# Re-timing of the second mixer's attention pipeline: when probability-value products, transposes, output splitting and the early output projection are issued

A Trainium2 kernel in Tile, reviewed for correctness before it was run.

## The reference

~~~python
import math
import jax, jax.numpy as jnp
from jax import lax
import numpy as np
D_MODEL = 1024
BATCH = 1
SEQ = 512
DEPTH = 2
HEAD_DIM = 64
A_GROUPS = ((128, 1), (512, 4), (2048, 16))
A_HEADS_PER_GROUP = 4
A_HEADS = A_HEADS_PER_GROUP * len(A_GROUPS)
A_WIDTH = A_HEADS * HEAD_DIM
B_HEADS = D_MODEL // HEAD_DIM
B_WIDTH = B_HEADS * HEAD_DIM
N_A = DEPTH // 2
N_B = DEPTH - N_A
D_FF = 2816
CONV_W = 3
ROPE_DIM = HEAD_DIM // 4
ROPE_THETA = 500000.0
BLK = 128
EPS = 1e-6
NEG = -1e30
kernel_name = "yoco_dilated_fox_convffn_trunk"
def rms_norm(x, g):
    x32 = x.astype(jnp.float32)
    y = x32 * lax.rsqrt(jnp.mean(x32 * x32, axis=-1, keepdims=True) + EPS)
    return (y * g.astype(jnp.float32)).astype(x.dtype)
def rope_tables(T):
    pos = jnp.arange(T, dtype=jnp.float32)
    inv = ROPE_THETA ** (-jnp.arange(0, ROPE_DIM, 2, dtype=jnp.float32) / ROPE_DIM)
    ang = pos[:, None] * inv[None, :]
    return jnp.cos(ang), jnp.sin(ang)
def apply_rope(t, cos, sin):
    half = ROPE_DIM // 2
    c = cos[None, :, None, :].astype(t.dtype)
    s = sin[None, :, None, :].astype(t.dtype)
    x1 = t[..., :half]
    x2 = t[..., half:ROPE_DIM]
    return jnp.concatenate([x1 * c - x2 * s, x2 * c + x1 * s, t[..., ROPE_DIM:]], axis=-1)
def banded_attention(q, k, v, n_back):
    N, L, H, D = q.shape
    nb = L // BLK
    qb = q.reshape(N, nb, BLK, H, D)
    kb = k.reshape(N, nb, BLK, H, D)
    vb = v.reshape(N, nb, BLK, H, D)
    def with_prev(t):
        prev = jnp.pad(t[:, :-1], ((0, 0), (1, 0), (0, 0), (0, 0), (0, 0)))
        return jnp.concatenate([prev, t], axis=2)
    kc, vc = with_prev(kb), with_prev(vb)
    s = jnp.einsum('nbqhd,nbkhd->nbhqk', qb, kc).astype(jnp.float32) * (D ** -0.5)
    rel = (jnp.arange(BLK)[:, None] + BLK) - jnp.arange(2 * BLK)[None, :]
    band = (rel >= 0) & (rel <= n_back)
    has_prev = (jnp.arange(nb)[:, None, None] > 0) | (jnp.arange(2 * BLK)[None, None, :] >= BLK)
    mask = band[None] & has_prev
    s = jnp.where(mask[None, :, None], s, NEG)
    m = jnp.max(s, axis=-1, keepdims=True)
    p = jnp.exp(s - m)
    l = jnp.sum(p, axis=-1, keepdims=True)
    o = jnp.einsum('nbhqk,nbkhd->nbqhd', (p / l).astype(v.dtype), vc)
    lse = (m + jnp.log(l))[..., 0]
    return o.reshape(N, L, H, D), lse.transpose(0, 1, 3, 2).reshape(N, L, H)
def dilated_mixer(xn, w_qkv, w_o, cos, sin):
    B, T, _ = xn.shape
    qkv = xn @ w_qkv
    q, k, v = jnp.split(qkv, 3, axis=-1)
    q = apply_rope(q.reshape(B, T, A_HEADS, HEAD_DIM), cos, sin)
    k = apply_rope(k.reshape(B, T, A_HEADS, HEAD_DIM), cos, sin)
    v = v.reshape(B, T, A_HEADS, HEAD_DIM)
    G = A_HEADS_PER_GROUP
    outs, lses = [], []
    for g, (window, r) in enumerate(A_GROUPS):
        L = T // r
        Lp = -(-L // BLK) * BLK
        def gather(t):
            t = t[:, :, g * G:(g + 1) * G].reshape(B, L, r, G, HEAD_DIM)
            t = t.transpose(0, 2, 1, 3, 4).reshape(B * r, L, G, HEAD_DIM)
            return jnp.pad(t, ((0, 0), (0, Lp - L), (0, 0), (0, 0)))
        o, lse = banded_attention(gather(q), gather(k), gather(v), window // r)
        o = o[:, :L].reshape(B, r, L, G, HEAD_DIM).transpose(0, 2, 1, 3, 4).reshape(B, T, G, HEAD_DIM)
        lse = lse[:, :L].reshape(B, r, L, G).transpose(0, 2, 1, 3).reshape(B, T, G)
        outs.append(o)
        lses.append(lse)
    alpha = jax.nn.softmax(jnp.stack(lses, axis=0), axis=0)
    o = jnp.concatenate([outs[g] * alpha[g][..., None].astype(outs[g].dtype)
                         for g in range(len(A_GROUPS))], axis=2)
    return o.reshape(B, T, A_WIDTH) @ w_o
def fox_mixer(xn, w_q, w_o, k, v, c):
    B, T, _ = xn.shape
    q = (xn @ w_q).reshape(B, T, B_HEADS, HEAD_DIM)
    c_t = c.transpose(0, 2, 1)
    scale = HEAD_DIM ** -0.5
    outs = []
    for i in range(T // BLK):
        q0, q1 = i * BLK, (i + 1) * BLK
        s = jnp.einsum('bqhd,bkhd->bhqk', q[:, q0:q1], k[:, :q1]).astype(jnp.float32) * scale
        s = s + (c_t[:, :, q0:q1, None] - c_t[:, :, None, :q1])
        causal = jnp.arange(q0, q1)[:, None] >= jnp.arange(q1)[None, :]
        s = jnp.where(causal, s, NEG)
        p = jax.nn.softmax(s, axis=-1).astype(v.dtype)
        outs.append(jnp.einsum('bhqk,bkhd->bqhd', p, v[:, :q1]))
    o = jnp.concatenate(outs, axis=1)
    return o.reshape(B, T, B_WIDTH) @ w_o
def conv_ffn(xn, w_up, cw, cb, w_down):
    a = xn @ w_up
    T = a.shape[1]
    ap = jnp.pad(a, ((0, 0), (CONV_W - 1, 0), (0, 0)))
    a = sum(ap[:, j:j + T] * cw[j] for j in range(CONV_W)) + cb
    gate, val = jnp.split(a, 2, axis=-1)
    return (jax.nn.gelu(gate, approximate=True) * val) @ w_down
def setup_inputs(seed: int = 0) -> dict:
    key = jax.random.key(seed)
    ks = jax.random.split(key, 14)
    def nrm(k, shape, fan_in):
        return jax.random.normal(k, shape, jnp.float32) * fan_in ** -0.5
    return {
        "x": jax.random.normal(ks[0], (BATCH, SEQ, D_MODEL), jnp.float32),
        "norm_gains": 1.0 + 0.05 * jax.random.normal(ks[1], (DEPTH, 4, D_MODEL), jnp.float32),
        "w_qkv_a": nrm(ks[2], (N_A, D_MODEL, 3 * A_WIDTH), D_MODEL),
        "w_o_a": nrm(ks[3], (N_A, A_WIDTH, D_MODEL), A_WIDTH),
        "w_q_b": nrm(ks[4], (N_B, D_MODEL, B_WIDTH), D_MODEL),
        "w_o_b": nrm(ks[5], (N_B, B_WIDTH, D_MODEL), B_WIDTH),
        "kv_norm": 1.0 + 0.05 * jax.random.normal(ks[6], (D_MODEL,), jnp.float32),
        "w_kvf": nrm(ks[7], (D_MODEL, 2 * B_WIDTH + B_HEADS), D_MODEL),
        "b_f": 3.0 + 0.5 * jax.random.normal(ks[8], (B_HEADS,), jnp.float32),
        "w_up": nrm(ks[9], (DEPTH, D_MODEL, 2 * D_FF), D_MODEL),
        "conv_w": nrm(ks[10], (DEPTH, CONV_W, 2 * D_FF), CONV_W),
        "conv_b": 0.01 * jax.random.normal(ks[11], (DEPTH, 2 * D_FF), jnp.float32),
        "w_down": nrm(ks[12], (DEPTH, D_FF, D_MODEL), D_FF),
    }
def reference(x, norm_gains, w_qkv_a, w_o_a, w_q_b, w_o_b, kv_norm, w_kvf, b_f,
              w_up, conv_w, conv_b, w_down):
    B, T, _ = x.shape
    cos, sin = rope_tables(T)
    h = x
    k_sh = v_sh = c_sh = None
    for l in range(DEPTH):
        g = norm_gains[l]
        if l < N_A:
            mix = dilated_mixer(rms_norm(h, g[0]), w_qkv_a[l], w_o_a[l], cos, sin)
        else:
            if l == N_A:
                kvf = rms_norm(h, kv_norm) @ w_kvf
                k_sh = kvf[..., :B_WIDTH].reshape(B, T, B_HEADS, HEAD_DIM)
                v_sh = kvf[..., B_WIDTH:2 * B_WIDTH].reshape(B, T, B_HEADS, HEAD_DIM)
                log_f = jax.nn.log_sigmoid((kvf[..., 2 * B_WIDTH:] + b_f).astype(jnp.float32))
                c_sh = jnp.cumsum(log_f, axis=1)
            j = l - N_A
            mix = fox_mixer(rms_norm(h, g[0]), w_q_b[j], w_o_b[j], k_sh, v_sh, c_sh)
        h = h + rms_norm(mix, g[1])
        f = conv_ffn(rms_norm(h, g[2]), w_up[l], conv_w[l], conv_b[l], w_down[l])
        h = h + rms_norm(f, g[3])
    return h
_drawn_inputs = setup_inputs
def setup_inputs(seed=0):
    import zlib
    import numpy as np
    out = dict(_drawn_inputs(seed))
    spreads = {}
    factors = {'conv_b': 4.734}
    for name, (base, spread) in spreads.items():
        noise = np.random.default_rng([zlib.crc32(name.encode()), seed]).standard_normal(out[name].shape)
        drawn = base * np.exp(spread * noise) if base else spread * noise
        out[name] = __import__('jax').numpy.asarray(drawn.astype(out[name].dtype))
    for name, factor in factors.items():
        out[name] = (out[name] * factor).astype(out[name].dtype)
    return out
~~~

## The kernel before

This version passed the check below.

Parts that the change does not touch are left out, as marked.

~~~python
from contextlib import ExitStack
from itertools import chain
import concourse.bass as bass
import concourse.tile as tile
from concourse import mybir
from concourse.masks import make_identity
from concourse._compat import with_exitstack
F32 = mybir.dt.float32
F32R = mybir.dt.float32r
BF16 = mybir.dt.bfloat16
AF = mybir.ActivationFunctionType
ALU = mybir.AluOpType
D = 1024
T = 512
NB = 4
KD = D // 128
HD = 64
DFF = 2816
NF = DFF // 128
EPS = 1e-6
NEG = -1e30
BIG = 3.0e38
PAIRS = tuple(range(2, 20, 2))
ND = NF // 2
LAST = 3
class Weights:
# ... lines 27 to 32 left out
    def load(self, n):
        while self.n_dma < min(n, len(self.pieces)):
            raw = self.new_raw(self.n_dma)
            for dst, src in self.pieces[self.n_dma](raw):
# ... lines 37 to 83 left out
    def split(self, n):
        while self.n_split < min(n, len(self.pieces)):
            self.high()
            self.low()
# ... lines 88 to 92 left out
def trunk_kernel(ctx, tc, x, norm_gains, w_qkv_a, w_o_a, w_q_b, w_o_b, kv_norm, w_kvf, b_f,
# ... lines 94 to 96 left out
    cst = ctx.enter_context(tc.tile_pool(name="cst", bufs=1))
    p8 = ctx.enter_context(tc.tile_pool(name="p8", bufs=16))
    p4 = ctx.enter_context(tc.tile_pool(name="p4", bufs=10))
    p2 = ctx.enter_context(tc.tile_pool(name="p2", bufs=8))
    sml = ctx.enter_context(tc.tile_pool(name="sml", bufs=6))
    psp = ctx.enter_context(tc.tile_pool(name="psp", bufs=8, space=bass.MemoryType.PSUM))
    def t8(shape, dt=F32, name="t8"):
        return p8.tile(shape, dt, tag="t8", name=name)
    def t4(shape, dt=F32, name="t4"):
        return p4.tile(shape, dt, tag="t4", name=name)
    def t2(shape, dt=F32, name="t2"):
        return p2.tile(shape, dt, tag="t2", name=name)
    def bank(shape, name="bank"):
        return psp.tile(shape, F32, tag="ps", name=name)
    def small(n, name):
        return sml.tile([128, n], F32, tag=name, name=name)
# ... lines 113 to 156 left out
    for hf in range(2):
        for s in range(4):
            add(lambda raw, hf=hf, s=s: [(raw.rearrange("p (k c) -> p k c", k=2),
                                          cols(w_kvf, 2 * s, 2, 1024 + hf * 512, 512))])
            if hf == 1 and s == 0:
                add_cols(w_q_b[0], 0)
        if hf == 0:
# ... lines 164 to 176 left out
    W = Weights(nc, new_raw, lambda: t8([128, 2, 1024], F32R, name="w"), pieces)
    ctx.enter_context(tc.manual_schedule())
    h = cst.tile([128, NB, D], F32, name="h")
# ... lines 180 to 185 left out
    eps_t = cst.tile([128, 1], F32, name="eps_t")
    dve.memset(eps_t, EPS)
    g_row = sml.tile([8, 128], F32, tag="grow", name="g_row", bufs=1)
# ... lines 189 to 204 left out
    act.activation(sml.tile([128, 1], F32, tag="sd", name="warm"), eps_t, AF.Sqrt)
    ident = cst.tile([128, 128], F32, name="ident")
# ... lines 207 to 210 left out
    gcol0 = sml.tile([128, 8], F32, tag="gcol0", name="gcol0", bufs=1)
# ... lines 212 to 220 left out
    mask0 = cst.tile([128, 256], F32, name="mask0")
    mask2 = cst.tile([128, 128], F32, name="mask2")
    pool.memset(mask0, 0.0)
    pool.affine_select(mask0[:, 0:128], mask0[:, 0:128], pattern=[[1, 128]], compare_op=ALU.is_ge,
                       fill=NEG, base=0, channel_multiplier=-1)
    pool.affine_select(mask0[:, 128:256], mask0[:, 128:256], pattern=[[-1, 128]], compare_op=ALU.is_ge,
                       fill=NEG, base=0, channel_multiplier=1)
    same = cst.tile([128, 4], F32, name="same")
    def mm3(o, ah, al, bh, bl, first, last, shared=False):
# ... lines 230 to 304 left out
    ALL, LO, HI = slice(0, 512), slice(0, 256), slice(256, 512)
    class Proj:
# ... lines 307 to 309 left out
        def weight(self, kc):
            while len(self.w) <= kc:
                self.w[len(self.w)] = W.get()
            return self.w[kc]
        def step(self, kc, b, hf):
# ... lines 315 to 319 left out
            mm3(self.banks[b, hf], ah[:, s], al[:, s], w[0][:, H2[hf]], w[1][:, H2[hf]], kc == 0, kc == self.KC - 1)
        def both(self, kc, b):
            if (kc, b) not in self.done:
                self.done.add((kc, b))
                for hf in range(2):
                    self.step(kc, b, hf)
        def finish(self, bd, ahead, hook=None):
            n = self.KC - self.R
            if hook is None:
                for kc in range(n):
                    for b in range(NB):
                        self.both(kc, b)
                    self.w[kc] = None
            else:
                self.weight(n - 1)
                for b in range(NB):
                    if b == 2:
                        hook()
                    for kc in range(n):
                        self.both(kc, b)
            for b in range(NB):
                for hf in range(2):
                    for i in range(self.R):
                        if b == 0 and hf == 0:
                            W.ahead = ahead + self.R - i
                        self.step(n + i, b, hf)
# ... lines 346 to 371 left out
    class SharedBoundary(Boundary):
# ... lines 373 to 376 left out
        def half(self, i, n, hf, o):
            b = self.order[i]
            self.mix.half(b, n, hf, o)
            if (i, n) == (3, 0):
                self.transpose(self.order[1], lambda: self.norm(self.order[2]))
            elif n == 0 and i >= 1:
                self.norm(self.order[i - 1])
            if n == 1:
# ... lines 385 to 418 left out
    class Final:
# ... lines 420 to 425 left out
        def half(self, i, n, hf, o):
            self.mix.half(self.order[i], n, hf, o)
            if n and i != NB - 2:
                self.out(self.order[i])
        def part(self, b, n, o, c0):
# ... lines 431 to 462 left out
    def conv_columns(rows):
# ... lines 464 to 466 left out
        cp = sml.tile([128, 4, 44], F32, tag="conv", name="conv", bufs=1)
# ... lines 468 to 497 left out
    def ffn(l, bd, cp, nxt, gain, ahead):
# ... lines 499 to 527 left out
        XA, XB = [], []
# ... lines 529 to 625 left out
        H = slice(0, 512), slice(512, 1024)
# ... lines 627 to 703 left out
        def down(nxt, ahead):
# ... lines 705 to 742 left out
            for i, b in enumerate(nxt.order):
                if ahead and i < 3:
                    W.split(W.n_split + 1)
                if b >= 2:
# ... lines 747 to 750 left out
                    for bp in range(2):
                        p_1(last[0] - 2 + i, bp)
                    if ahead and i == 1:
                        W.split(W.n_split + 1)
                    continue
                narrow = nxt.narrow and i == NB - 1
                for j in last:
                    p_11(j, b, slice(0, 256) if narrow else slice(0, 512))
# ... lines 759 to 771 left out
        def half_mm(o, w, x, s, start):
            for k in range(4):
                mm3(o, w[:, 0, k, :], w[:, 1, k, :], x[0][:, k, s], x[1][:, k, s], start and k == 0, k == 3, True)
        def up(w, o, kcs):
            wh, wl = (t.rearrange("p (k c) -> p k c", k=8) for t in w)
# ... lines 777 to 820 left out
        for i, p in enumerate(pairs):
# ... lines 822 to 834 left out
            else:
# ... lines 836 to 839 left out
                a.tap(0)
            if n and prev:
                n.take("A21", "A22")
                n.s1()
# ... lines 844 to 857 left out
            p.sum_3()
            if n and prev:
                n.s3()
            if prev:
# ... lines 862 to 869 left out
            p.sum_4()
            if n and prev:
                n.high("S3")
            if prev:
# ... lines 874 to 941 left out
    st0 = sml.tile([128, 4, 8], F32, tag="st0", name="st0", bufs=1)
    st = sml.tile([128, 3, 4, 8], F32, tag="st", name="st", bufs=1)
    xT = new_xT("xa")
    xP = new_xT("xp")
    rt = sml.tile([128, 2, 4], F32, tag="rt", name="rt", bufs=1)
# ... lines 947 to 957 left out
    def factor(g, b):
        return rt[:, min(g, 1), b:b + 1]
    def by_fourth(a, spec="p k (l r) -> p k r l"):
        return a.rearrange(spec, r=4)
# ... lines 962 to 971 left out
    def qk_post(g, b, o):
# ... lines 973 to 976 left out
        tu = t2([128, 2, 8, 16], name="tu")
        rb = 4 * min(g, 1) + b
        c2 = rp[:, rb, None, 0:16].to_broadcast([128, 8, 16])
        s_lo = rp[:, rb, None, 16:24].to_broadcast([128, 8, 8])
# ... lines 981 to 993 left out
    P = {}
    def softmax(g, b, hd, s, mask, p):
        keep = st[:, g, b] if g else st0[:, b]
        dve.tensor_tensor_reduce(p, s, mask, -0.125, BIG, ALU.add, ALU.min, keep[:, hd:hd + 1])
        act.activation(p, p, AF.Exp, bias=keep[:, hd:hd + 1], scale=-1.0, accum_out=keep[:, 4 + hd:5 + hd])
    def scores(g, b):
# ... lines 1000 to 1029 left out
    def p_transpose(g, b):
        if b == 0:
            PT[g] = [t8([128, 4, 4, 128], name=f"PT{g}_{i}") for i in range(2 if g == 0 else 1)]
        for pr in range(len(PT[g])):
            p = P.pop((g, b, pr))
            o = bank([128, 4, 128], name="pT_ps")
            js = [0, 1, 2, 3] if (g or b) else [1, 3]
            pf = p.rearrange("p a c -> p (a c)")
            for j in js:
# ... lines 1039 to 1050 left out
    def factors():
        m, l = st[:, :, :, 0:4], st[:, :, :, 4:8]
        mn = sml.tile([128, 4, 4], F32, tag="f_mn", name="f_mn", bufs=1)
        f = sml.tile([128, 3, 4, 4], F32, tag="f_f", name="f_f", bufs=1)
        w = sml.tile([128, 3, 4, 4], F32, tag="f_w", name="f_w", bufs=1)
        dve.tensor_tensor(mn, m[:, 0], m[:, 1], ALU.min)
        dve.tensor_tensor(mn, mn, m[:, 2], ALU.min)
        dve.tensor_tensor(f, mn[:, None].to_broadcast([128, 3, 4, 4]), m, ALU.subtract)
        act.activation(f, f, AF.Exp)
# ... lines 1060 to 1091 left out
    OT = {}
# ... lines 1093 to 1126 left out
    L = later
# ... lines 1128 to 1269 left out
    gcol = sml.tile([128, 16], F32, tag="gcol", name="gcol", bufs=1)
# ... lines 1271 to 1282 left out
    wfp = sml.tile([128, 8, 48], F32R, tag="wfp", name="wfp", bufs=1)
# ... lines 1284 to 1286 left out
    bfc = sml.tile([16, 1], F32, tag="bfc", name="bfc", bufs=1)
# ... lines 1288 to 1307 left out
    def gates():
# ... lines 1309 to 1319 left out
        dve.tensor_scalar(u, z, -1.0, None, ALU.mult)
        dve.tensor_tensor(u, u, z, ALU.min)
        act.activation(e, u, AF.Exp)
        yield
        dve.tensor_scalar(u, e, 1.0, None, ALU.add)
        dve.scalar_tensor_tensor(e, u, -1.0, e, ALU.add, ALU.subtract)
        dve.tensor_scalar(z, z, 0.0, None, ALU.min)
        lg = t2([16, T], name="lg")
        act.activation(lg, u, AF.Ln)
# ... lines 1329 to 1350 left out
        (act.copy if b % 2 else dve.tensor_copy)(Vt[hf][:, b, :], o)
    down1 = down_sums([(1, j) for j in range(6)], in_two, pool, 1, 0)
    first, second = bd2.order[:2], bd2.order[2:]
    gate = gates()
    banks = {b: bank([128, 512], name="v_ps") for b in bd2.order}
    wv = []
    W.ahead = 1
    for sp_, b in [(sp_, b) for b in bd2.order for sp_ in (0, 2)]:
        if len(wv) < 4:
            wv += [value_weight(), value_weight()]
        for s in (sp_, sp_ + 1):
            values(banks, wv[s], s, (b,))
        if (sp_, b) == (0, first[1]):
            bd2.transpose(second[0], lambda: bd2.norm(second[1]))
        if (sp_, b) == (0, second[0]):
            bd2.transpose(second[1])
            W.ahead = 3
        if b in second:
            W.split(min(W.n_split + 1, W.n_get + W.ahead))
            if sp_ == 2:
                for bb in (first[second.index(b)], b):
                    keep_values(0, bb, banks[bb])
    del wv
    next(down1)
    cks = {}
    def load_ck(j):
        t = t4([128, 2, T], name="ck")
        s = cd[2 * j:2 * j + 2, :]
        sp.dma_start(t, bass.AP(tensor=s.tensor, offset=s.offset, ap=[[0, 128], [T, 2], [1, T]]))
        cks[j] = t
    qT = {}
    qps = {}
    def q_part(j, i):
        if j >= 8:
            return
        if i == 0:
            qps[j] = (bank([128, T], name="q_ps"), [t.rearrange("p (k c) -> p k c", k=8) for t in W.get()])
        o, (wh, wl) = qps[j]
        for kc in (2 * i, 2 * i + 1):
            bh, bl = xs(xTq, kc, ALL)
            mm3(o, wh[:, kc, :], wl[:, kc, :], bh, bl, kc == 0, kc == KD - 1)
    def q_high(j):
        if j >= 8:
            return
        o = qps[j][0]
        qT[j] = t = t8([128, 2, 2, T], F32R, name="qst")
        for hh in range(2):
            own, _ = halves(hh)
            act.copy(t[own, 0, hh], o[own])
    def q_low(j):
        if j >= 8:
            return
        o, t = qps.pop(j)[0], qT[j]
        queue = sp if j else pool
        for c in (slice(0, 256), slice(256, T)) if j == 1 else (ALL,):
            for hh in range(2):
                own, other = halves(hh)
                dve.tensor_tensor(t[other, 0, hh, c], o[own, c], t[own, 0, hh, c].bitcast(F32), ALU.subtract)
            queue.dma_start(t[0:64, 1, :, c].bitcast(F32), t[64:128, 0, :, c].bitcast(F32))
            queue.dma_start(t[64:128, 1, :, c].bitcast(F32), t[0:64, 0, :, c].bitcast(F32))
    cd = tc.dram_tile([16, T], F32, name="cd")
    xTq = [], []
    for c in range(8):
        keys(c)
        for kc in range(2 * c, min(2 * c + 2, KD)):
            if kc % 4 == 0:
                for part, name in zip(xTq, ("xqh", "xql")):
                    part.append(t8([128, 4, T], F32R, name=f"{name}{kc // 4}"))
            bd2.second(xTq, kc)
        if 1 <= c <= 5:
            next(gate)
        if c in (0, 1):
            next(down1)
        if c == 6:
            sp.dma_start(cd, c8)
    cqp = bank([128, 4, 16], name="cq_ps")
    for b in range(4):
        pe.transpose(cqp[:, b, :], c8[:, b * 128:(b + 1) * 128], ident[:16, :16])
    cq = sml.tile([128, 4, 16], F32, tag="cq", name="cq", bufs=1)
    dve.tensor_copy(cq, cqp)
    banks = [bank([128, 512], name="v_ps") for _ in range(4)]
    for s in range(4):
        values(banks, value_weight(), s, range(4))
        next(down1, None)
        if s == 0:
            W.ahead = 2
            q_part(0, 0)
            q_part(0, 1)
            load_ck(0)
        elif s == 1:
            q_part(0, 2)
        elif s == 2:
            q_part(0, 3)
            q_high(0)
            q_low(0)
    for b in range(4):
        keep_values(1, b, banks[b])
    prob = {}
    bia = {}
    def f_bias(j, i):
        n = (i + 1) * 128
        bias = t4([128, 2, T], name="bias")
        for hh in range(2):
            hd = 2 * j + hh
            pool.tensor_scalar(bias[:, hh, :n], cks[j][:, hh, :n], -1.0, cq[:, i, hd:hd + 1], ALU.mult, ALU.add)
        pool.affine_select(bias[:, :, n - 128:n], bias[:, :, n - 128:n], pattern=[[0, 2], [-1, 128]],
                           compare_op=ALU.is_ge, fill=NEG, base=0, channel_multiplier=1)
        bia[j, i] = bias
    def f_scores(j, i):
        n = (i + 1) * 128
        nn = max(n, 256)
        if i < 2:
            o = bank([128, 2, 256], name="s_ps")
            s = [o[:, hh] for hh in range(2)]
        else:
            s = [bank([128, T], name="s_ps") for _ in range(2)]
        for hh in range(2):
            hd = 2 * j + hh
            k = kst[hd // 4][:, hd % 4, :nn]
            for m in range(2):
                pe.matmul(s[hh][:, :nn], qT[j][:, m, hh, i * 128:(i + 1) * 128], k, start=m == 0, stop=m == 1)
        return s
    def f_exp(j, i, s):
        n = (i + 1) * 128
        bias = bia.pop((j, i))
        p = t4([128, 2, T], name="prob")
        nm, ls = small(2, "nm"), small(2, "ls")
        for hh in range(2):
            dve.tensor_tensor_reduce(p[:, hh, :n], s[hh][:, :n], bias[:, hh, :n], -0.125, BIG, ALU.add, ALU.min,
                                     nm[:, hh:hh + 1])
            act.activation(p[:, hh, :n], p[:, hh, :n], AF.Exp, bias=nm[:, hh:hh + 1], scale=-1.0,
                           accum_out=ls[:, hh:hh + 1])
        prob[j, i] = (p, ls)
    def f_norm(j, i):
        n = (i + 1) * 128
        p, ls = prob[j, i]
        rl = small(2, "rl")
        dve.reciprocal(rl, ls)
        for hh in range(2):
            dve.tensor_scalar(p[:, hh, :n], p[:, hh, :n], rl[:, hh:hh + 1], None, ALU.mult)
    pT = {}
    def f_transpose(j, i):
        p, _ = prob.pop((j, i))
        for hh in range(2):
            if i >= 2 or hh == 0:
                o = bank([128, 4, 128], name="pT_ps")
                t = t2([128, 4, 128], name="pT")
            k0 = (i + 1) * hh if i < 2 else 0
            for k in range(i + 1):
                pe.transpose(o[:, k0 + k, :], p[:, hh, k * 128:(k + 1) * 128], ident)
            if i >= 2 or hh == 1:
                act.copy(t[:, :k0 + i + 1], o[:, :k0 + i + 1])
            pT[j, i, hh] = t[:, k0:k0 + i + 1]
    ops = {}
    OTb = {}
    def f_pv(j, i):
        if i == 0:
            ops[j] = bank([128, T], name="o_ps")
        o = ops[j]
        for k in range(i + 1):
            for hh in range(2):
                hd = 2 * j + hh
                pe.matmul(o[64 * hh:64 * hh + 64, i * 128:(i + 1) * 128],
                          Vt[hd // 8][:, k, (hd % 8) * 64:(hd % 8) * 64 + 64], pT[j, i, hh][:, k, :],
                          start=k == 0, stop=k == i)
        del pT[j, i, 0], pT[j, i, 1]
    def f_out_high(j):
        o = ops[j]
        if j % 2 == 0:
            OTb[j // 2] = t8([128, 2, 2, T], F32R, name=f"OTb{j // 2}")
        t = OTb[j // 2]
        act.copy(t[:, 0, j % 2, :], o)
    def f_out_low(j):
        o, t = ops.pop(j), OTb[j // 2]
        dve.tensor_tensor(t[:, 1, j % 2, :], o, t[:, 0, j % 2, :].bitcast(F32), ALU.subtract)
    units = [(j, i) for j in range(8) for i in range(4)]
    po = Proj(8, 4, lambda kc: (OTb[kc // 2][:, 0, kc % 2, :], OTb[kc // 2][:, 1, kc % 2, :]))
    wo = W.n_get + 7
    fill = [(kc, b) for b in range(2) for kc in range(4)]
    W.ahead, W.ahead_dma = 1, 1
    for i in range(3):
        q_part(1, i)
        if i == 0:
            W.split(W.n_get + 1)
    f_bias(0, 0)
    N = len(units)
    pv_next = 0
    down1 = down_sums([(1, 9), (1, 10)], in_one, pool, 2, 0)
    for n in range(N + 3):
        live = n < N
        if live:
            j, i = units[n]
            if i == 0 and j + 1 < 8:
                load_ck(j + 1)
            if (j, i) == (6, 0):
                W.ahead_dma = 2
                W.load(W.n_split + 3)
            s = f_scores(j, i)
        if 1 <= n <= N:
            f_norm(*units[n - 1])
        if live:
            f_exp(j, i, s)
            if n + 1 < N:
                f_bias(*units[n + 1])
            if i == 1:
                q_low(j + 1)
            if i == 2 and 2 <= j < 6:
                W.minus()
                W.low_added()
            if i == 2 and j < 2 or (j, i) == (6, 0) or (j, i) >= (6, 2):
                W.low()
            if i == 3 and j:
                f_out_low(j - 1)
            q_part(j + 1 + (i > 0), (i + 3) % 4)
            if (j, i) in ((7, 1), (7, 2)):
                next(down1)
        if 2 <= n < N + 2:
            f_transpose(*units[n - 2])
        if n == N - 6:
            po.both(*fill[0])
        if n % 4 == 2:
            while pv_next < n - 2:
                ju, iu = units[pv_next]
                pv_next += 1
                f_pv(ju, iu)
                if iu == 3:
                    f_out_high(ju)
        if live and i == 0:
            q_high(j + 1)
        if live and (i == (j < 2) or (j, i) == (5, 3) if j < 6
                     else (j, i) >= (6, 1) and W.n_split < wo + 4):
            W.high()
    for _ in range(2):
        next(down1)
    f_out_low(7)
    W.ahead, W.ahead_dma = 4, 2
    cp = conv_columns(load_conv(1))
    bd = Boundary(load_gain(norm_gains[1, 1], "gain11"), load_gain(norm_gains[1, 2], "gain12"), "xc")
    po.finish(bd, 4)
    ffn(1, bd, cp, Final(None), norm_gains[1, 3], 0)
_INS = ["x", "norm_gains", "w_qkv_a", "w_o_a", "w_q_b", "w_o_b", "kv_norm", "w_kvf", "b_f",
        "w_up", "conv_w", "conv_b", "w_down"]
_OUTS = [((1, 512, 1024), "float32")]
def _rope_table():
    import numpy as np
    inv = np.float32(500000.0) ** (-np.arange(0, 16, 2, dtype=np.float32) / np.float32(16))
    ang = np.arange(T, dtype=np.float32)[:, None] * inv.astype(np.float32)[None, :]
    c, s = np.cos(ang), np.sin(ang)
    t = np.concatenate([c, c, -s, s], axis=1).astype(np.float32)
    n = np.arange(T)
    g1 = n.reshape(128, 4).T.reshape(-1)
    return np.ascontiguousarray(t[np.concatenate([n, g1])].reshape(8, 128, 32).transpose(1, 0, 2))
def kernel(**inputs):
    import numpy as _np
    import concourse.bacc as _bacc
    import concourse.tile as _tile
    from concourse import mybir as _mybir
    from concourse.bass_utils import run_bass_kernel_spmd as _run
    nc = _bacc.Bacc("TRN2", target_bir_lowering=False, num_devices=1)
    arrays, args = {}, []
    vals = [(name, _np.ascontiguousarray(inputs[name])) for name in _INS] + [("rope", _rope_table())]
    for name, a in vals:
        arrays[f"in_{name}_dram"] = a
        args.append(nc.dram_tensor(f"in_{name}_dram", a.shape, _mybir.dt.from_np(a.dtype), kind="ExternalInput").ap())
    for i, (shape, dtype) in enumerate(_OUTS):
        dt = _mybir.dt.from_np(_np.dtype(dtype))
        args.append(nc.dram_tensor(f"out_{i}_dram", shape, dt, kind="ExternalOutput").ap())
    with _tile.TileContext(nc) as tc:
        trunk_kernel(tc, *args)
    r = _run(nc, [arrays], core_ids=[0])
    return r.results[0]["out_0_dram"]
~~~

## The change

The change shifts the software pipeline over the 32 (head pair, block) units of the forgetting attention. The value products of a head pair move one trip later and ahead of that trip's transposes, so TensorE has ready work. The low part of each finished output is taken at the start of the head pair after next, once its high part exists. The output projection's first eight (chunk, block) steps are spread one per trip over the last trips, to fill TensorE while the softmax drains.

~~~diff
--- before.py
+++ after.py
@@ -1547,10 +1547,14 @@
                 W.load(W.n_split + 3)
             s = f_scores(j, i)
         if 1 <= n <= N:
             f_norm(*units[n - 1])
+        if n == N:
+            f_out_low(n // 4 - 2)
         if live:
             f_exp(j, i, s)
+            if i == 0 and j >= 2:
+                f_out_low(j - 2)
             if n + 1 < N:
                 f_bias(*units[n + 1])
             if i == 1:
                 q_low(j + 1)
@@ -1558,24 +1562,22 @@
                 W.minus()
                 W.low_added()
             if i == 2 and j < 2 or (j, i) == (6, 0) or (j, i) >= (6, 2):
                 W.low()
-            if i == 3 and j:
-                f_out_low(j - 1)
             q_part(j + 1 + (i > 0), (i + 3) % 4)
             if (j, i) in ((7, 1), (7, 2)):
                 next(down1)
-        if 2 <= n < N + 2:
-            f_transpose(*units[n - 2])
-        if n == N - 6:
-            po.both(*fill[0])
-        if n % 4 == 2:
-            while pv_next < n - 2:
+        if n % 4 == 3 or n == N + 2:
+            while pv_next < min(n - 3, N):
                 ju, iu = units[pv_next]
                 pv_next += 1
                 f_pv(ju, iu)
                 if iu == 3:
                     f_out_high(ju)
+        if 2 <= n < N + 2:
+            f_transpose(*units[n - 2])
+        if N - 6 <= n < N + 2:
+            po.both(*fill[n - N + 6])
         if live and i == 0:
             q_high(j + 1)
         if live and (i == (j < 2) or (j, i) == (5, 3) if j < 6
                      else (j, i) >= (6, 1) and W.n_split < wo + 4):
~~~

## The check

The check is the build for the chip, then a run in the instruction-level simulator with its race detector on. The run must end, and the outputs must be finite and agree with the reference within bounds. The ways it can end:

A. it passes
B. a data race: two accesses to the same memory (SBUF, PSUM or DRAM) that nothing orders, a PSUM bank conflict among them
C. a semaphore race: a wait that different increments can meet, or an increment or clear that is not ordered with a wait and can change what the wait sees
D. deadlock or hang: instructions wait on each other for ever, whether the build finds the cycle, the simulator stops, or the run times out
E. NaN or inf turns up in an output or on the way
F. wrong values: finite, but they differ from the reference by more than the check allows
G. a read of memory that was never written or still holds another tile's data, or an access out of bounds
H. the build refuses the kernel: no space, an operand or instruction that the hardware rules do not allow, or a check of the builder such as low-precision accumulation
I. the chip stops the program with an error

## The review, before the run

`units` has N = 32 entries and `for n in range(N + 3)` is unchanged, so n runs from 0 to 34.

**Value products, the riskiest place.** The old gate `n % 4 == 2` with `pv_next < n - 2` ran at n = 6, 10, …, 34. At n = 34 its bound was 32, so units 28 to 31 were done.

The new gate is `if n % 4 == 3 or n == N + 2` with `while pv_next < min(n - 3, N)`:
- n = 7: bound 4, units 0–3, then `f_out_high(0)`.
- n = 11, 15, …, 27: four units each, then `f_out_high(1)` to `f_out_high(5)`.
- n = 31: bound 28, units 24–27, then `f_out_high(6)`.
- n = 34: bound min(31, 32) = 31, units 28, 29 and 30 only.

No trip n = 35 exists, so unit 31 = (7, 3) never reaches `f_pv`. As `if iu == 3` is the only path to the high copy, `f_out_high(7)` is never called. The `min(..., N)` never binds, because n - 3 is at most 31.

**Consequence.** After the loop, `f_out_low(7)` still runs. `ops.pop(7)` succeeds because `f_pv(7, 0)` made the bank, and `OTb[3]` exists because `f_out_high(6)` made it. Python therefore raises nothing. The instruction reads two regions that were not written:
- `o` over all 512 columns, although columns 384:512 of that bank tile got no matmul. The Trainium skill's PSUM page says that starting an accumulation clears status bits and leaves data alone, so these columns hold an earlier bank tile's bytes.
- `t[:, 0, 1, :]` of `OTb[3]`, which only `f_out_high(7)` would have written. The `t8` tag has 16 slots reused many times, so these bytes most likely belong to an earlier tile.

The simulator refuses such a read. Were it allowed, `po.finish` would use the same unwritten high part for chunk 7.

**Low part of outputs.** `f_out_low(j - 2)` runs at n = 8, 12, …, 28 for pairs 0–5, and `f_out_low(n // 4 - 2)` at n = 32 gives pair 6. Each follows its high copy by one trip. Pairs 0–6 are safe.

**Product before transpose in a trip.** At n = 7 the last unit used is 3, transposed at n = 5. At n = 31 it is 27, transposed at n = 29. At n = 34 all 32 are transposed. Safe. The `pT` tiles of (7, 3) are written and never read, which holds no slot once those writes have finished.

**Early projection.** `fill[n - N + 6]` covers indices 0–7 over n = 26–33. Chunks 0–3 need outputs 0–3, whose low parts are done by n = 20. `done` stops `finish` from repeating a step. By the visible highs and lows, four projection weight pieces are prepared by (6, 3). The hidden `W.get` may prepare one more at n = 29, which the slot count allows.

**PSUM banks.** The projection holds 2 banks from n = 26 and 4 from n = 30. At n = 31, the 4 projection banks, 2 score banks, 1 output bank and 1 transpose bank make 8. Score and transpose banks are freed by instructions already issued. The output bank of pair 6 is freed at n = 32, where no new scores are issued. No cycle is seen.

**SBUF slots.** A weight piece is one `t8` tile holding both parts. At n = 15 the live tiles are 3 key, 2 value, 2 output, 2 query, 4 activation and 2 weight tiles, 15 of 16. Near the end the count is about 11. The `t2` tiles of transposed probabilities live one trip longer. The most that wait for products are the six from four units (one each for i < 2, two otherwise), plus two more at n = 6, where unit 4 adds one. That fits 8 slots, since at n = 7 the products now precede unit 5's transpose. `tu` no longer competes here.

**Races and semaphores.** Tile adds the waits for the tile accesses that it sees, and the change adds no manual semaphore or DMA.

**Numerics.** Accumulation order within each bank is unchanged for the units that run.

The place deserving least trust is the bound of the `while` on the last trip.

A 1%, B 1%, C 0%, D 4%, E 5%, F 2%, G 85%, H 2%, I 0%.

Forecast: G.

## The result

The version read memory that it had not written, or went out of bounds.

~~~text
RuntimeError: Attempt to read data for psum tensor o_ps_7956 (id: 296) accessed memory that's potentially conflicting with
  - s_ps_7860 (line 110, id: 288)
~~~

## The repair

A later version passed the same check. Against the failing version:

~~~diff
--- before.py
+++ after.py
@@ -1561,19 +1561,19 @@
             if i == 2 and 2 <= j < 6:
                 W.minus()
                 W.low_added()
             if i == 2 and j < 2 or (j, i) == (6, 0) or (j, i) >= (6, 2):
                 W.low()
             q_part(j + 1 + (i > 0), (i + 3) % 4)
             if (j, i) in ((7, 1), (7, 2)):
                 next(down1)
         if n % 4 == 3 or n == N + 2:
-            while pv_next < min(n - 3, N):
+            while pv_next < (n - 3 if n < N else N):
                 ju, iu = units[pv_next]
                 pv_next += 1
                 f_pv(ju, iu)
                 if iu == 3:
                     f_out_high(ju)
         if 2 <= n < N + 2:
             f_transpose(*units[n - 2])
         if N - 6 <= n < N + 2:
             po.both(*fill[n - N + 6])
~~~

## Why

**The fault.** The value products are issued by these lines of the changed version:

`if n % 4 == 3 or n == N + 2:`
`while pv_next < min(n - 3, N):`

N is 32 and the loop is `for n in range(N + 3)`, so n ends at 34. The gate opens at n = 3, 7, …, 31 and once more at n = 34.

- At n = 3 the bound is 0 and nothing runs.
- At n = 7, 11, …, 31 the bound is 4, 8, …, 28, so each of these trips runs one head pair whole. After n = 31, `pv_next` is 28.
- At n = 34 the bound is min(31, 32) = 31. Units 28, 29 and 30 run, which are (7, 0), (7, 1) and (7, 2). Unit 31, which is (7, 3), does not run.

The version before opened the gate at `n % 4 == 2` with the bound `n - 2`. Its last trip was also n = 34, with bound 32. The change moved the gate and the bound by one trip. The regular sequence would now end at n = 35, outside the loop. The added trip at `N + 2` stands in for it, but `n - 3` there is one short. The `min` with N never acts, since n - 3 is at most 31.

**How the message comes about.** `f_pv(7, 0)` makes the bank `ops[7]`. Each unit writes `o[64 * hh:64 * hh + 64, i * 128:(i + 1) * 128]`, so three units write columns 0 to 383 on all 128 partitions. Columns 384 to 511 get no matmul.

`f_out_high(7)` hangs on `if iu == 3` and is never called. After the loop `f_out_low(7)` runs regardless, and its `dve.tensor_tensor(t[:, 1, j % 2, :], o, ...)` reads all 512 columns of `o`.

All banks share the tag "ps" and eight slots. The unwritten columns therefore still belong to an earlier tile of that slot. The tool names it: an `o_ps` tile read where the bytes belong to an `s_ps` tile, a score bank. Pairs 0 to 6 run all four units before either output copy, so of the eight pairs' banks pair 7's is the only one that is read with a gap.

The same instruction also reads `t[:, 0, 1, :]` of `OTb[3]`, which only `f_out_high(7)` would have written. The message shown does not mention that read.

**The repair.** One line changes: `while pv_next < (n - 3 if n < N else N):`. For n up to 31 the bound is as it was. At n = 34 it is 32, so `f_pv(7, 3)` and then `f_out_high(7)` run. The transposes that unit 31 needs were issued at n = 33.

This cures the fault. The missing column block of pair 7 is now computed, and both regions that `f_out_low(7)` reads are written. No memset or narrowed read hides anything. The repaired version passed, so the moved `f_out_low` calls, the swapped order of products and transposes, and the spread of `po.both`, all of which it keeps, have nothing to do with the failure.

**Not settled.** The evidence does not tell which unit's scores `s_ps_7860` held. Nor does it tell whether the unwritten part of `OTb[3]` would have been refused by itself.

## On a chip

Yes: nothing in the code would stop the run, and by the Trainium skill's PSUM page a first matmul clears status bits and not data, so the last 128 query positions of heads 14 and 15 would take old bank contents as their attention output. The high half of that chunk would also come from unwritten SBUF; the low half is formed by subtracting the same bytes, which may partly cancel this, but `mm3` is not printed in full. This rests on that page and the code, not on a chip run.

## The review in hindsight

The review was right in cause and letter. The deciding step was to evaluate the gate on its last real trip: "n = 34: bound min(31, 32) = 31, units 28, 29 and 30 only." From there it followed the missing unit to the read, "although columns 384:512 of that bank tile got no matmul", and said that those bytes belong to an earlier bank tile. The tool's message confirms this with a score bank as the earlier tile. It also checked that `ops.pop(7)` and `OTb[3]` exist, which ruled out a plain Python error at build time.

One real flaw lies elsewhere. In the slot count for `t2` it wrote "plus two more at n = 6, where unit 4 adds one", which contradicts itself. By `f_transpose`, units 0 to 3 make 1 + 1 + 2 + 2 = 6 tiles and unit 4 makes one, so 7 wait after n = 6. The conclusion that 8 slots suffice stands.

## What to carry to other kernels

When a software pipeline's stage is moved by a trip, evaluate its gate and its bound on the last trip that the loop really makes, and check that every unit has been drained. An extra flush trip needs a bound that reaches the end; a `min(…, N)` whose first argument never gets to N only looks like one. Then look at what is called unconditionally after the loop: here it read a whole bank of which three quarters had been written.
